# A change to a kernel

A Trainium2 kernel in raw Bass. Each change is traced through the code before it is run; then its result is given, and at the end why.

## The inputs

From the reference program:

~~~python
D_MODEL = 2048
BATCH = 1
SEQ = 256
DEPTH = 2
CTX_LEN = 256
GRID_W = 64
N_EVEN = (DEPTH + 1) // 2
N_ODD = DEPTH // 2
ADA_CHUNKS = 6
NORM_EPS = 1e-6
A_WIDTH = D_MODEL // 2
A_HEAD_DIM = 64
A_HEADS = A_WIDTH // (2 * A_HEAD_DIM)
ROPE_BASE = 10000.0
Q_BLOCK = 128
B_WIDTH = D_MODEL - A_WIDTH
B_HEAD_DIM = 64
B_HEADS = B_WIDTH // B_HEAD_DIM
DECAY_LORA = 64
ICLR_LORA = 64
GATE_LORA = 160
GN_EPS = 64e-5
B_COLS = 3 * B_WIDTH + 2 * DECAY_LORA + 2 * ICLR_LORA + GATE_LORA
IN_COLS = 3 * A_WIDTH + B_COLS
CONV_WIDTH = 31
CONV_CH = D_MODEL
D_FF = 4 * D_MODEL
kernel_name = 'hybrid_diffattn_rwkv7_conformer_dit'
~~~

The reference program's inputs, by name, type and shape:

~~~text
x: float32 [1, 256, 2048]
c: float32 [1, 2048]
ctx: float32 [1, 256, 2048]
c_ctx: float32 [2048]
ada_w: float32 [2, 2048, 12288]
ada_b: float32 [2, 12288]
norm1_g: float32 [2, 2048]
norm2_g: float32 [2, 2048]
mlp_w1: float32 [2, 2048, 8192]
mlp_w2: float32 [2, 8192, 2048]
mix_in_w: float32 [1, 2048, 6560]
mix_out_w: float32 [1, 2048, 2048]
q_norm_g: float32 [1, 64]
k_norm_g: float32 [1, 64]
lambda_q1: float32 [1, 64]
lambda_k1: float32 [1, 64]
lambda_q2: float32 [1, 64]
lambda_k2: float32 [1, 64]
subln_g: float32 [1, 128]
shift_mu: float32 [1, 3488]
decay_w0: float32 [1, 2, 1024]
decay_up: float32 [1, 2, 64, 1024]
iclr_a0: float32 [1, 2, 1024]
iclr_up: float32 [1, 2, 64, 1024]
gate_up: float32 [1, 160, 1024]
k_k: float32 [1, 1024]
k_a: float32 [1, 1024]
r_k: float32 [1, 16, 64]
gn_w: float32 [1, 1024]
gn_b: float32 [1, 1024]
conv_pw1_w: float32 [1, 2048, 4096]
conv_pw1_b: float32 [1, 4096]
conv_dw_w: float32 [1, 31, 2048]
conv_dw_b: float32 [1, 2048]
conv_ln_g: float32 [1, 2048]
conv_ln_b: float32 [1, 2048]
conv_pw2_w: float32 [1, 2048, 2048]
conv_pw2_b: float32 [1, 2048]
~~~

## The kernel

This version passes the check below. Parts that the changes do not touch are left out, as marked.

~~~python
from contextlib import ExitStack
import itertools
import numpy as np
import concourse.bass as bass
from concourse import mybir
ALU = mybir.AluOpType
ACT = mybir.ActivationFunctionType
F32 = mybir.dt.float32
F32R = mybir.dt.float32r
AX_X = mybir.AxisListType.X
P = 128
D = 2048
KT = D // P
# ... lines 14 to 16 left out
NB = 512
CHUNK = 4
NCH = KT // CHUNK
AW = 1024
HEADS = 8
HD = 64
# ... lines 23 to 34 left out
LEVELS = 6
# ... lines 36 to 80 left out
        self.eng.wait_ge(self.sem, self.base + self.n)
    def link(self, ins):
        self.inc(ins)
        self.wait()
    def enter(self, i, per):
        self.start, self.per = self.base + self.n, per
        self.base, self.n = i * per + self.start, 0
    def leave(self, trips):
        assert self.n == self.per, ("steps per iteration", self.n)
        self.base, self.n = self.start + trips * self.per, 0
def rows_of(v):
    return v.rearrange("(j p) -> j p", p=P)
P0 = dict(n1g0=0, n1g1=16, n2g0=32, n2g1=48, dwb=64, lng=80, lnb=96)
P0_ROWS = 112
P1 = dict(pw1b=0, mu=32, a0=60, kk=76, ka=84, rk=92, gnw=100, gnb=108)
P1_ROWS = 116
(C_MR, C_MK, C_MV, C_A0, C_A1, C_KK, C_KA, C_RK, C_GW, C_GB) = range(10)
C_HR, C_OR, C_OKA = 10, 13, 16
C_N = 17
# ... lines 100 to 110 stand in the diff
    def __init__(self, reg, off):
        self.reg, self.off = reg, off
    def n(self, per, c=0):
        return self.reg * per + (self.off * per + c)
    def ds(self, n, first=0):
        return bass.ds(self.reg * n + (self.off * n + first), n)
    def next(self):
        return Pass(self.reg, self.off + 1)
    def last(self):
        return Pass(self.reg, self.off - 1)
def rwkv_memory(nc):
    t = {}
    with ExitStack() as s:
        def sb(name, *shape, dt=F32):
            t[name] = s.enter_context(nc.sbuf_tensor("rw_" + name, list(shape), dt))
        sb("smask", P, 2, 4 * P)
        sb("lmask", P, LEVELS, 2, HB)
        sb("tri", P, 2, P + 1)
        sb("blk", P, P)
# ... lines 130 to 190 left out
def build_trunk(nc, a, out):
    with ExitStack() as top:
# ... lines 193 to 201 left out
        raw = sb(top, "raw", [P, NCH, CHUNK, NB])
# ... lines 203 to 230 left out
        with ExitStack() as s:
            split_hi = sb(s, "split_hi", [P, NCH, CHUNK, NB], F32R)
            split_lo = sb(s, "split_lo", [P, NCH, CHUNK, NB], F32R)
# ... lines 234 to 250 left out
            with ExitStack() as t:
                gpad = sb(t, "gpad", [P, KT, SEQ + 2 * PADW])
                cu = sb(t, "cu", [P, KT, SEQ])
        rw, at = rwkv_memory(nc)
        stage = hbuf[:, 0, :].rearrange("p (b n) -> p b n", n=NB)
        turn = hbuf[:, 1, 0:2 * NB].rearrange("p (s n) -> p s n", n=NB)
        table = lambda n: hbuf[:, 1, 2 * NB + n * P:2 * NB + (n + 1) * P].rearrange("p (t d) -> p t d", d=HD)
        cos_k, sin_k, cos_q, sin_q = table(0), table(1), table(2), table(3)
        gain_k, gain_q = table(4)[:, 0, :], table(4)[:, 1, :]
        head_k = hbuf[:, 1, 0:4 * P].rearrange("p (t n) -> p t n", n=P)
        head_q = hbuf[:, 1, 4 * P:6 * P].rearrange("p (t n) -> p t n", n=P)
        lq = hbuf[:, 1, 2 * NB + 5 * P:2 * NB + 7 * P].rearrange("p (i d) -> p i d", d=HD)
        turn_ss, turn_std = hbuf[:, 1, 4 * NB - P:4 * NB - P + 16], hbuf[:, 1, 4 * NB - P + 16:4 * NB - P + 32]
        sub, lam = hbuf[:, 1, 4 * NB - P + 32:4 * NB - P + 33], hbuf[:, 1, 4 * NB - P + 40:4 * NB - P + 48]
        raw_in = [sem(f"raw_in{c}") for c in range(NCH)]
        hi_done, lo_done = sem("hi_done"), sem("lo_done")
        pe_chunk = sem("pe_chunk")
        pe_ada = sem("pe_ada")
        ada_part = sem("ada_part")
        ada_st = sem("ada_st")
# ... lines 271 to 277 stand in the diff
        COLS = P0_ROWS + P1_ROWS + 2 * 96
        cst_in, cv_in, rows_in, x_in = sem("cst_in"), sem("cv_in"), sem("rows_in"), sem("x_in")
        init_done, sig_done, s_ready = sem("init_done"), sem("sig_done"), sem("s_ready")
        pt_ps, pt_ok = sem("pt_ps"), sem("pt_ok")
        xt_ok = sem("xt_ok")
        ADA_ORDER = [0, 4, 1, 5, 2, 6, 3, 7]
        mt_ps, cols_ok = sem("mt_ps"), sem("cols_ok")
        norm_std, norm_xn, tr_ps, tr_ts, tr_hi, tr_lo = (sem(n) for n in ("norm_std", "norm_xn", "tr_ps", "tr_ts", "tr_hi", "tr_lo"))
        norm_sq, norm_sum = sem("norm_sq"), sem("norm_sum")
        mix_ev_a, mix_ev_d = sem("mix_ev_a"), sem("mix_ev_d")
        mix_st = [sem(f"mix_st{b}") for b in range(4)]
        dve_s, act_s = sem("dve_steps"), sem("act_steps")
        bar = sem("stage_end")
        gate_in = sem("gate_in")
        out_done = sem("out_done")
        pool_go = sem("pool_go")
        w = {"in": a["mix_in_w"][0], "out": a["mix_out_w"][0], "pw1": a["conv_pw1_w"][0], "pw2": a["conv_pw2_w"][0]}
        def ada_src(layer, col):
            return a["ada_w"][layer].rearrange("(p k) n -> p k n", k=KT)[:, :, bass.ds(col, NB)]
        def weight_src(mat, col, n=NB, row=0):
            return mat[bass.ds(row, D), bass.ds(col, n)].rearrange("(k p) n -> p k n", p=P)
        def send(sp, src, n, before, between=None):
            for c in range(NCH):
                if before is not None:
                    kind, i = before
                    if kind == "product":
                        sp.wait_ge(hi_done, i * 4 + (c + 1))
                        sp.wait_ge(lo_done, i * 4 + (c + 1))
                    else:
                        sp.wait_ge(pe_ada, i * 4 + (c + 1))
                sp.dma_start(raw[:, c, :, 0:n], src[:, c * CHUNK:(c + 1) * CHUNK, :]).then_inc(raw_in[c], 16)
                if between:
                    between(c)
        def send_ada(sp, layer, col, before):
            send(sp, ada_src(layer, col), NB, before)
        def pe_ada_chunk(pe, q, b, c, acc, evicted=None):
            if c == 0 and evicted is not None:
                pe.wait_ge(ada_part, evicted)
            pe.wait_ge(raw_in[c], b * 16 + 16)
            for kk in range(CHUNK):
                mm = pe.matmul(ps[32 * kk:32 * kk + 32, ADA_ACC[acc], :], s32[:, c * CHUNK + kk, :], raw[:, c, kk, :],
                               start=(c == 0), stop=(c == NCH - 1))
            mm.then_inc(pe_ada, 1)
# ... lines 321 to 328 left out
        def act_ada(act, layer, col, q, slot, stored, acc):
            act.wait_ge(pe_ada, q * 4 + 4)
            act.wait_ge(ada_st, stored)
            nc.scalar.activation(part[:, slot, :], ps[:, ADA_ACC[acc], :], ACT.Copy).then_inc(ada_part, 1)
            act.wait_ge(ada_part, q + 1)
            act.dma_start(mod_d[layer, :, bass.ds(col, NB)], part[0:P:32, slot, :]).then_inc(ada_st, 16)
        def act_split(act, m, b, n=NB, behind=None, chunks=range(NCH)):
            for c in chunks:
# ... lines 337 to 339 left out
                nc.scalar.activation(split_hi[:, c, :, 0:n], raw[:, c, :, 0:n], ACT.Copy).then_inc(hi_done, 1)
                if behind:
                    behind(c)
        def dve_split(dve, m, chunks=range(NCH), n=NB):
            for c in chunks:
                dve_split_chunk(dve, m, c, n)
        def dve_split_chunk(dve, m, c, n=NB):
            dve.wait_ge(hi_done, m * 4 + (c + 1))
            nc.vector.tensor_tensor(split_lo[:, c, :, 0:n], raw[:, c, :, 0:n], split_hi[:, c, :, 0:n],
                                    ALU.subtract).then_inc(lo_done, 1)
        def pe_product(pe, m, groups, before_chunk=None, bank_free=None):
            for c in range(NCH):
                if before_chunk:
                    before_chunk(c)
                pe.wait_ge(hi_done, m * 4 + (c + 1))
                pe.wait_ge(lo_done, m * 4 + (c + 1))
# ... lines 356 to 370 left out
        def pe_joined(pe, m, base, before_chunk=None, bank_free=None):
            for c in range(NCH):
                if before_chunk:
                    before_chunk(c)
                pe.wait_ge(hi_done, m * 4 + (c + 1))
                pe.wait_ge(lo_done, m * 4 + (c + 1))
# ... lines 377 to 387 left out
        def pe_transposes(pe, n0, src, tiles):
            per = NB // (tiles * P)
            for i in range(KT // per):
# ... lines 391 to 393 left out
                for j in range(per):
                    for t in range(tiles):
                        k = i * per + j
                        o = (j * tiles + t) * P
                        tr = pe.transpose(ps[:, n % 4, o:o + P], src[:, t, k * P:(k + 1) * P], ident[:, :])
# ... lines 399 to 444 left out
        def act_first_split(act, c):
            act.wait_ge(raw_in[c], ADA_A * 16 + 16)
            act.wait_ge(norm_xn, 1)
            nc.scalar.activation(split_hi[:, c, :, :], raw[:, c, :, :], ACT.Copy).then_inc(hi_done, 1)
        HELD = range(NCH - 1)
# ... lines 450 to 515 left out
            steps.link(nc.vector.reciprocal(small[:, 8:8 + tiles], small[:, 4:4 + tiles]))
            for t in range(tiles):
                ins = nc.vector.tensor_scalar(xn[:, t, :], x[:, t, :], small[:, 8 + t:9 + t], None, ALU.mult)
            ins.then_inc(norm_xn, 1)
        def mod_columns(pe, n):
            for m in range(n):
                mm = pe.matmul(ps[:, 6, 32 * m:32 * m + 32], mrow[:, m, :], sel[:, :], start=True, stop=True)
            mm.then_inc(mt_ps, 1)
        def parts_of(layer, chunk):
            return 4 if (layer, chunk) in PARTED else 1
        def load_mod_rows(pool, m, layer, chunk):
            for o in range(2):
                for g in range(parts_of(layer, chunk + o)):
                    r0, col = 32 * g + 16 * o, (chunk + o) * D
                    pool.dma_start(mrow[r0:r0 + 16, m, :], rows_of(mod_d[layer, g, col:col + D])).then_inc(rows_in, 16)
        GATES = [(0, 2), (0, 5), (1, 2), (1, 5)]
        GATE_END = [sum(16 + 16 * parts_of(*x) for x in GATES[:n + 1]) for n in range(4)] + [0]
        def gate_bias(pool, l, c):
            pool.dma_start(gate[:, :], a["ada_b"][l:l + 1, c * D:(c + 1) * D].to_broadcast([P, D])).then_inc(gate_in, 16)
# ... lines 535 to 541 stand in the diff
            eng.wait_ge(bar, 4 * n)
        def mix_bank(m, lane):
            return lane + 4 * (m % 2)
        def mix_out(m):
            if m < 6:
                tts = [2, 3] if m < 2 else [0, 1, 2, 3]
                banks = [0, 2] if m < 2 else [0, 1, 2, 3]
                return [(b, qkv_d[t * P:(t + 1) * P, m * NB:(m + 1) * NB], P, 0) for b, t in zip(banks, tts)]
            res = []
            for j in range(4):
                r0 = (m - 6) * NB + j * P
                rows = min(P, B_COLS - r0)
                t0 = SEQ if m < 8 or r0 >= GL0 else 0
                res.append((j, rwkv_d[r0:r0 + rows, t0:TOK], rows, t0))
            return res
        def mix_groups(m):
            g = []
            for b, dst, rows, t0 in mix_out(m):
                if m < 6:
                    t = (2 + b // 2) if m < 2 else b
                    g.append((False, (0, NB), lambda k, t=t: mx_hi[:, k, t * P:(t + 1) * P],
                              lambda k, t=t: mx_lo[:, k, t * P:(t + 1) * P], ps[:, mix_bank(m, b), :], True))
                else:
                    g.append((True, (b * P, (b + 1) * P), lambda k, t0=t0: mx_hi[:, k, t0:TOK],
                              lambda k, t0=t0: mx_lo[:, k, t0:TOK], ps[:, mix_bank(m, b), 0:TOK - t0], True))
            return g
        def evacuated(m, bank):
# ... lines 569 to 582 stand in the diff
                M_STEPS.append(min(M_STEPS[-1] + STEP_RATE[m], ADA_M * KT))
        M_SUM = {}
        for b in range(ADA_M):
            t = next(j for j in range(len(M_STEPS)) if M_STEPS[j] >= (b + 1) * KT) + 1
            while t % NCH not in (1, 2) or t in M_SUM:
                t += 1
            M_SUM[t] = b
        M_INSIDE = M_SUM
        def load_piece(sp, n):
            b, k = divmod(n, KT)
            layer, col = mix_ada(b)
            if n >= M_BUF:
                sp.wait_ge(macc_ok, n - M_BUF + 1)
            sp.dma_start(piece[n % M_BUF], ada_src(layer, col)[:, k, :]).then_inc(piece_in[n % M_BUF], 16)
        def piece_step(dve, n):
            b, k = divmod(n, KT)
            acc, scale = macc[b % 3], s32[:, k, 0:1]
            dve.wait_ge(piece_in[n % M_BUF], 16 * (n // M_BUF + 1))
            if k == 0:
                if b >= 3:
                    dve.wait_ge(mrow_ps, b - 2)
                nc.vector.tensor_scalar(acc, piece[n % M_BUF], scale, None, ALU.mult).then_inc(macc_ok, 1)
            else:
                dve.wait_ge(macc_ok, n)
                nc.vector.scalar_tensor_tensor(out=acc, in0=piece[n % M_BUF], scalar=scale, in1=acc,
                                               op0=ALU.mult, op1=ALU.add).then_inc(macc_ok, 1)
        def sum_rows(pe, m, c, b):
            pe.wait_ge(macc_ok, (b + 1) * KT)
            if m >= 1:
                pe.wait_ge(mix_ev_a, evacuated(m - 1, c - 1))
            pe_partition_sums(pe, mix_bank(m + 1, c - 1), macc[b % 3]).then_inc(mrow_ps, 1)
        def keep_rows(act, m, c, b):
            layer, col = mix_ada(b)
            act.wait_ge(mrow_ps, b + 1)
            act.wait_ge(mrow_st, 16 * b)
            nc.scalar.activation(mline, ps[:, mix_bank(m + 1, c - 1), 0:P], ACT.Copy).then_inc(mrow_ok, 1)
            act.wait_ge(mrow_ok, b + 1)
            store_rows(act, layer, col, mline).then_inc(mrow_st, 16)
        def stored(m, bank):
            return sum(1 for n in range(m + 1) for b, *_ in mix_out(n) if b == bank)
        def stage_free(m, bank):
            if m <= 4:
                return turn_st, 32 * sum(1 for t in TURNS if t[0] < m)
            return mix_st[bank], 16 * (stored(m, bank) - stored(3, bank) - 1)
        at_cst, at_lam = sem("at_cst"), sem("at_lam")
        at_qk_in, at_v_in = sem("at_qk_in"), sem("at_v_in")
        at_sq, at_ss, at_std, at_rp = sem("at_sq"), sem("at_ss"), sem("at_std"), sem("at_rp")
        turn_st, at_head_in = sem("turn_st"), sem("at_head_in")
        at_tp, at_kT, at_qT = (sem(n) for n in ("at_tp", "at_kT", "at_qT"))
        at_sc, at_mx, at_e, at_p, at_pt, at_pT_a, at_pT_d = (sem(n) for n in ("at_sc", "at_mx", "at_e", "at_p", "at_pt", "at_pT_a", "at_pT_d"))
        at_o, at_std2, at_on, at_ot, at_y = (sem(n) for n in ("at_o", "at_std2", "at_on", "at_ot", "at_y"))
        SC_BANKS = [2, 3, 6, 7]
# ... lines 635 to 641 left out
        def turn_squares(act, n):
            m, (b0, b1) = TURNS[n]
            act.wait_ge(mix_ev_a if b0 < 2 else mix_ev_d, evacuated(m, b0))
            act.wait_ge(mix_ev_a if b1 < 2 else mix_ev_d, evacuated(m, b1))
# ... lines 646 to 740 left out
        def rwkv_pool(pool, first):
            R = rw["rkv"]
            def load_inputs(x):
                pool.wait_ge(rws["v"], x.n(1, 1))
                pool.wait_ge(rws["z_ps"], x.n(2, 2))
                pool.wait_ge(rws["a_ps"], x.n(2, 2))
                pool.sem_inc(pool_go, 1)
                for j, r0 in ((1, AW), (2, 2 * AW)):
                    pool.dma_start(R[:, j, :, 1:SEQ + 1], rwkv_d[x.ds(P, r0), :].rearrange("p (s t) -> p s t", s=2)).then_inc(rws["in"], 16)
                pool.dma_start(R[:, 0, 1, 1:SEQ + 1], rwkv_d[x.ds(P), SEQ:TOK]).then_inc(rws["in"], 16)
                pool.dma_start(rw["wup"][0:HD, :, :], a["decay_up"][0].rearrange("d r n -> r d n")[:, :, x.ds(P)]).then_inc(rws["in"], 16)
                pool.dma_start(rw["aup"][:, :], a["iclr_up"][0].rearrange("d r n -> (d r) n")[:, x.ds(P)]).then_inc(rws["in"], 16)
                pool.dma_start(rw["wup"][HD:HD + 1, :, :], a["decay_w0"][:, :, x.ds(P)]).then_inc(rws["in"], 16)
            def load_gate_up(x):
                pool.wait_ge(rws["g_ps"], x.n(1, 1))
                pool.sem_inc(pool_go, 1)
                pool.dma_start(rw["gup"][:, 0, :], a["gate_up"][0, 0:P, x.ds(P)]).then_inc(rws["gin"], 16)
                pool.dma_start(rw["gup"][0:32, 1, :], a["gate_up"][0, P:GATE, x.ds(P)]).then_inc(rws["gin"], 16)
            if first:
                load_inputs(Pass(0, 0))
                return
            stage_end(pool, 2)
            with pool.Fori(0, HEADS - 1) as i:
# ... lines 764 to 770 stand in the diff
            for j, r0 in enumerate((WL0, AL0)):
                act.dma_start(lora_in[:, j, :, 1:SEQ + 1], rwkv_d[r0:r0 + P, :].rearrange("p (s t) -> p s t", s=2)).then_inc(rws["lora"], 16)
            act.dma_start(gate_rows[:, 0, 1:SEQ + 1], rwkv_d[GL0:GL0 + P, SEQ:TOK]).then_inc(rws["lora"], 16)
            act.dma_start(gate_rows[0:32, 1, 1:SEQ + 1], rwkv_d[GL0 + P:GL0 + GATE, SEQ:TOK]).then_inc(rws["lora"], 16)
        def act_lora_squash(act):
            W = rws
            act.wait_ge(W["init"], 1)
            nc.scalar.activation(rw["th"][:, 0, :], rw["t12"][:, 0, :], ACT.Tanh).then_inc(W["cst2"], 1)
            act.wait_ge(W["cst2"], 1)
            act.dma_start(rw["th"][0:HD, 1, :], rw["th"][HD:P, 0, :]).then_inc(W["th"], 16)
            act.wait_ge(W["init"], 2)
            nc.scalar.activation(rw["sg"][:, 0, :], rw["t12"][:, 1, 0:SEQ], ACT.Sigmoid).then_inc(W["cst2"], 1)
            nc.scalar.activation(rw["sg"][0:32, 1, :], rw["t12"][0:32, 1, SEQ:TOK], ACT.Sigmoid).then_inc(W["cst2"], 1)
        def act_constant_loads(act):
            for n in ("tri", "blk", "smask", "lmask"):
                t = rw[n]
                dst = t[:, :] if n == "blk" else (t[:, :, :, :] if n == "lmask" else t[:, :, :])
                src = a[n]
                if n == "smask" or n == "tri":
                    src = src.rearrange("p (d n) -> p d n", d=2)
                if n == "lmask":
                    src = src.rearrange("p (l d n) -> p l d n", l=LEVELS, d=2)
                act.dma_start(dst, src).then_inc(rws["cst"], 16)
        def rwkv_act(act, steps, attention):
# ... lines 795 to 810 left out
            def exponentials(x, ns):
                for n in ns:
                    d, pr = n // 2, n % 2
                    act.wait_ge(W["cum_ps"], x.n(4, n + 1))
                    src = ps[:, prep_bank(x, 5 + n), 0:2 * (P + 1)].rearrange("p (t s) -> p t s", t=2)
                    nc.scalar.activation(rw["ep"][:, d, 2 * pr:2 * pr + 2, :], src, ACT.Exp, scale=-C_DECAY)
                    nc.scalar.activation(rw["en"][:, d, 2 * pr:2 * pr + 2, :], src, ACT.Exp, scale=C_DECAY).then_inc(W["cum"], 1)
# ... lines 818 to 937 left out
        def dve_lora(dve, steps, part):
# ... lines 939 to 942 left out
            def shift(dst, src, tmp, half_mu, one_mu):
                steps.link(V.tensor_tensor(tmp, src[..., 0:SEQ], src[..., 2:SEQ + 2], ALU.add))
                steps.link(V.tensor_scalar(tmp, tmp, half_mu, None, ALU.mult))
                return V.scalar_tensor_tensor(out=dst, in0=src[..., 1:SEQ + 1], scalar=one_mu, in1=tmp, op0=ALU.mult, op1=ALU.add)
# ... lines 947 to 963 left out
        def rwkv_dve(dve, steps, attention):
# ... lines 965 to 977 left out
            def shift_sum(dst, src):
                steps.inc(V.tensor_tensor(dst, src[..., 0:SEQ], src[..., 2:SEQ + 2], ALU.add))
# ... lines 980 to 982 left out
            def shift_mix(dst, src, tmp, n):
                steps.wait()
                return V.scalar_tensor_tensor(out=dst, in0=src[..., 1:SEQ + 1], scalar=cur[:, C_OR + n:C_OR + n + 1], in1=tmp,
# ... lines 986 to 1167 left out
            def scan(x, last):
                for c in range(4):
# ... lines 1170 to 1177 left out
                    src = ps[:, 3, 0:2 * HD].rearrange("p (d s) -> p d s", d=2)
                    new, old = sp[:, c % 2, :, :], sp[:, 1 - c % 2, :, :]
                    if c:
                        steps.link(V.tensor_tensor(new, src, old, ALU.add))
                        src = new
                    for d in range(2):
                        ins = V.tensor_scalar(new[:, d, :], src[:, d, :], rw["pm"][:, d, c, 0:1], None, ALU.mult)
# ... lines 1185 to 1242 left out
        def rwkv_pe(pe, attention):
            W = rws
            R = rw
# ... lines 1246 to 1272 left out
            def turn(x, n):
# ... lines 1274 to 1279 left out
                d, src = (n - 1) // 2, R["kh"] if n % 2 else R["bh"]
                for t in range(4):
                    tile = R["v"][:, t * P:(t + 1) * P] if n == 0 else src[:, d, t, :]
# ... lines 1283 to 1523 left out
        M_OUT, M_MLP0 = MIX_M, MIX_M + 4
# ... lines 1525 to 1527 left out
        B_OFF = Q_ALL
# ... lines 1529 to 1540 left out
        MROW_LOADS = sum(parts_of(l, c + o) for l, c in ((0, 3), (1, 0)) for o in range(2))
# ... lines 1542 to 1551 left out
        for t in range(NCH * 32):
            L_STEPS.append(min(L_STEPS[-1] + (2, 2, 2, 1, 3, 2, 3, 2)[t // 16 % 2 * 4 + t % NCH], ADA_L * KT))
        L_SUM = {}
        for b in range(ADA_L):
            f = next(t for t in range(NCH * 32) if L_STEPS[t + 1] >= (b + 1) * KT)
            L_SUM[-(-(f + 1) // NCH)] = b
# ... lines 1558 to 1563 left out
        def late_step(dve, n):
# ... lines 1565 to 1567 left out
            if k == 0:
                if b >= 2:
                    dve.wait_ge(mrow_ps, ADA_M + b - 1)
# ... lines 1571 to 1575 left out
        def late_sum(pe, m, b):
            i, k = divmod(m, 8)
            pe.wait_ge(macc_ok, MIX_STEPS + (b + 1) * KT)
            if k == 0:
                pe.wait_ge(res_ps, 4 * i + 3)
                pe.wait_ge(tr_ts, TR0 + 8)
            elif k < 6:
                pe.wait_ge(sum_ok, 4 * i + min(k, 4))
            else:
                pe.wait_ge(res_ps, 4 * i + 5)
            if b:
                pe.wait_ge(mrow_ok, ADA_M + b)
            pe_partition_sums(pe, L_BANK[k], lacc[:, b % 2, :]).then_inc(mrow_ps, 1)
        def late_rows(act, m, b):
            act.wait_ge(mrow_ps, ADA_M + b + 1)
            if b:
                act.wait_ge(mrow_st, 16 * (ADA_M + b))
            nc.scalar.activation(lrow, ps[:, L_BANK[m % 8], 0:P], ACT.Copy).then_inc(mrow_ok, 1)
            act.wait_ge(mrow_ok, ADA_M + b + 1)
            store_rows(act, 1, 2 * D + b * NB, lrow).then_inc(mrow_st, 16)
# ... lines 1596 to 1602 stand in the diff
                        m = 8 * i + k
                        s_w = weight_src(a["mlp_w1"][l], i * D + k * NB) if k < 4 else weight_src(a["mlp_w2"][l], (k - 4) * NB, NB, i * D)
                        send(sp, s_w, NB, src(m0 + m))
            mlp(0, M_MLP0)
            for n in range(8):
                send(sp, weight_src(w["pw1"], n // 2 * NB + n % 2 * D), NB, src(M_PW1 + n))
            for n in range(4):
                send(sp, weight_src(w["pw2"], n * NB), NB, src(M_PW2 + n))
            mlp(1, M_MLP1)
            for k in range(4):
                sp.wait_ge(res_add, 36 + k + 1)
                sp.dma_start(out[0, :, k * NB:(k + 1) * NB].rearrange("(t p) n -> p t n", p=P), hbuf[:, :, k * NB:(k + 1) * NB]).then_inc(out_done, 16)
# ... lines 1615 to 1621 stand in the diff
            pool.dma_start(hbuf[:, :, :], a["x"][0].rearrange("(t p) d -> p t d", p=P)).then_inc(rest_in, 16)
            pool.wait_ge(mrow_zero, 1)
            load_mod_rows(pool, 0, 0, 3)
            load_mod_rows(pool, 1, 1, 0)
            for j, (n, (l, c)) in enumerate(((4, (0, 5)), (20, (1, 2)), (24, (1, 5)))):
                pool.wait_ge(res_add, n)
                if n == 4:
                    pool.wait_ge(mt_ps, 1)
                    for b in range(L_BUF):
                        load_late(pool, b)
                if n == 20:
                    pool.wait_ge(mrow_st, 16 * (ADA_M + ADA_L))
                gate_bias(pool, l, c)
                for g in range(parts_of(l, c)):
                    gate_part(pool, j + 1, l, c, g)
                if n == 4:
                    for b in range(L_BUF, ADA_L * KT):
                        load_late(pool, b)
                if n == 20:
# ... lines 1641 to 1645 left out
        def act_rest(act, steps):
# ... lines 1647 to 1651 left out
            act_split(act, M_OUT, M_OUT + B_OFF, NB, lambda c: rows_high(c + 1))
            for e in range(4):
                act_split(act, M_OUT + e + 1, M_OUT + e + 1 + B_OFF, chunks=HELD if e == 3 else range(NCH))
                if e:
                    act_squares(act, steps, e - 1, e)
            def norm(q, tr0, m):
                act_squares(act, steps, 3, (4, 20, 24)[q - 1])
                act_deviation(act, steps, q)
                act_split(act, m, m + B_OFF, chunks=[NCH - 1])
                act_high(act, tr0, 2, lambda i: xa_hi[:, 2 * i:2 * i + 2, :])
            def mlp_quarter(i, m0, abase, rbase, last, squares=False):
                for k in range(8):
                    m = i * 8 + (m0 + k)
                    if not (last and k == 7):
                        act_split(act, m + 1, m + (1 + B_OFF), NB,
                                  (lambda c, r=8 * i + k: late_rows(act, r, L_SUM[r]) if c == 2 and r in L_SUM else None) if squares else None,
                                  HELD if squares and (i, k) == (Q4 - 1, 7) else range(NCH))
# ... lines 1669 to 1683 left out
            for n in range(8):
# ... lines 1685 to 1689 left out
                for j in range(4):
                    src = ps[:, 4 + 2 * (n % 2) + j // 2, (j % 2) * SEQ:(j % 2 + 1) * SEQ]
                    bias = col_of("pw1b", (n % 2) * KT + 4 * b + j)
                    if n % 2 == 0:
                        ins = nc.scalar.activation(quad(tmpa[:, :, :])[:, j, :], src, ACT.Identity, bias=bias)
                    else:
                        ins = nc.scalar.activation(gpad[:, 4 * b + j, PADW:PADW + SEQ], src, ACT.Sigmoid, bias=bias)
# ... lines 1697 to 1716 left out
            for n in range(4):
                act_split(act, M_PW2 + n + 1, M_PW2 + n + 1 + B_OFF, chunks=HELD if n == 3 else range(NCH))
# ... lines 1719 to 1723 left out
        def dve_rest(dve, steps):
# ... lines 1725 to 1740 left out
            for c in range(4):
# ... lines 1742 to 1744 left out
                dve_split_chunk(dve, M_OUT, c)
# ... lines 1746 to 1756 left out
            def norm(q, tr0, o, m):
                if q == 2:
                    dve.wait_ge(mrow_st, 16 * (ADA_M + ADA_L))
                dve_rdiag(dve, q, steps)
                dve_split_chunk(dve, m, NCH - 1)
# ... lines 1762 to 1766 left out
            def mlp_quarter(i, m0, abase, rbase, last):
                for k in range(8):
                    m = i * 8 + (m0 + k)
                    if not (last and k == 7):
                        for c in HELD if m0 == M_MLP0 and (i, k) == (Q4 - 1, 7) else range(NCH):
# ... lines 1772 to 1794 left out
            for e in range(4):
                dve_split(dve, M_OUT + e + 1, HELD if e == 3 else range(NCH))
                residual(M_OUT + e, e)
# ... lines 1798 to 1832 left out
            for n in range(8):
                if n >= 2 and n % 2 == 0:
                    gate_block(n // 2 - 1)
                for c in range(NCH):
# ... lines 1837 to 1870 left out
            for n in range(4):
                dve_split(dve, M_PW2 + n + 1, HELD if n == 3 else range(NCH))
# ... lines 1873 to 1879 left out
        def pe_rest(pe):
# ... lines 1881 to 1884 left out
            for e in range(4):
# ... lines 1886 to 1889 left out
                pe_product(pe, M_OUT + e, token_groups(e % 2, xa_hi, xa_lo), ready,
# ... lines 1891 to 1903 left out
            def mlp(m0, abase, rbase, tr0):
                for i in range(Q4):
                    for k in range(8):
                        r = 8 * i + k
                        def rows_kept(r=r):
                            if m0 == M_MLP0 and sum(1 for x in L_SUM if x < r):
                                pe.wait_ge(mrow_ok, ADA_M + sum(1 for x in L_SUM if x < r))
# ... lines 1911 to 1935 left out
            pe.wait_ge(mrow_ok, ADA_M + ADA_L)
# ... lines 1937 to 1989 left out
        def _(sp):
            sp.dma_start(cvec[:, 0, :], a["c"].rearrange("a (p k) -> p (a k)", k=KT)).then_inc(cv_in, 16)
            sp.dma_start(cvec[:, 1, :], a["c_ctx"].rearrange("(p k) -> p k", k=KT)).then_inc(cv_in, 16)
            sp.dma_start(ident[:, :], a["ident"]).then_inc(cst_in, 16)
            sp.dma_start(sel[:, :], a["sel"]).then_inc(cst_in, 16)
            sp.dma_start(x4[:, 0:2, :], a["ctx"][0].rearrange("(t p) d -> p t d", p=P)).then_inc(x_in, 16)
            sp.dma_start(x4[:, 2:4, :], a["x"][0].rearrange("(t p) d -> p t d", p=P)).then_inc(x_in, 16)
            for q in range(ADA_A):
                send_ada(sp, 0, ADA_ORDER[q] * NB, ("ada", q - 1) if q else None)
            for m in range(MIX_M):
                n = min(NB, IN_COLS - m * NB)
                def pieces(c, m=m):
                    if m == 1 and c == 0:
                        sp.wait_ge(tr_lo, 16)
                        sp.wait_ge(col_ps, ADA_A)
                        sp.wait_ge(pt_ok, 1)
                        for k in range(M_BUF):
                            load_piece(sp, k)
                    elif m > 1:
                        t = 4 * (m - 2) + c
                        for k in range(M_STEPS[t] + M_BUF, min(M_STEPS[t + 1] + M_BUF, ADA_M * KT)):
                            load_piece(sp, k)
# ... lines 2012 to 2022 stand in the diff
            pool.wait_ge(init_done, 1)
            rows = [(0, "n1g0", a["norm1_g"][0]), (0, "n1g1", a["norm1_g"][1]), (0, "n2g0", a["norm2_g"][0]),
                    (0, "n2g1", a["norm2_g"][1]), (0, "dwb", a["conv_dw_b"][0]), (0, "lng", a["conv_ln_g"][0]),
                    (0, "lnb", a["conv_ln_b"][0]), (1, "pw1b", a["conv_pw1_b"][0]),
                    (1, "mu", a["shift_mu"][0, 0:27 * P]), (1, "a0", a["iclr_a0"][0].rearrange("d n -> (d n)")),
                    (1, "kk", a["k_k"][0]), (1, "ka", a["k_a"][0]), (1, "rk", a["r_k"][0].rearrange("h n -> (h n)")),
                    (1, "gnw", a["gn_w"][0]), (1, "gnb", a["gn_b"][0])]
            for t, name, v in rows:
                r0 = (P0 if t == 0 else P1)[name]
                pool.dma_start(prow[t][r0:r0 + v.shape[0] // P, :], rows_of(v)).then_inc(rows_in, 16)
            pool.dma_start(prow[1][P1["mu"] + 27:P1["mu"] + 28, 0:32], a["shift_mu"][0:1, 27 * P:B_COLS]).then_inc(rows_in, 16)
            pool.dma_start(dwr, a["conv_dw_w"][0]).then_inc(rows_in, 16)
            for l in range(2):
                pool.dma_start(brow[l][0:96, :], rows_of(a["ada_b"][l])).then_inc(rows_in, 16)
            for src, dst in ((a["cos"], cos_k), (a["sin"], sin_k)):
                pool.dma_start(dst, src.rearrange("p (a n) -> p a n", a=4)[:, 0:2, 0:HD]).then_inc(at_cst, 16)
            pool.dma_start(gain_k, a["k_norm_g"].to_broadcast([P, HD])).then_inc(at_cst, 16)
            pool.dma_start(gain_q, a["q_norm_g"].to_broadcast([P, HD])).then_inc(at_cst, 16)
            for i, n in enumerate(("lambda_q1", "lambda_k1", "lambda_q2", "lambda_k2")):
# ... lines 2042 to 2052 left out
            for b in range(4):
                pool.wait_ge(mix_st[b], 16 * (stored(MIX_M - 1, b) - stored(3, b)))
# ... lines 2055 to 2066 left out
        def _(act):
# ... lines 2068 to 2073 left out
            for q in range(ADA_A):
# ... lines 2075 to 2097 left out
            for m in range(MIX_M):
                if m + 1 < MIX_M:
                    act_split(act, m + 1, ADA_A + m + 1, min(NB, IN_COLS - (m + 1) * NB), lambda c, m=m: rows_at(m, c))
                else:
                    for c in range(NCH):
                        rows_at(m, c)
                act.wait_ge(pe_chunk, 4 * m + 4)
                for b, dst, r, t0 in mix_out(m):
                    if b < 2:
# ... lines 2107 to 2109 left out
                        nc.scalar.activation(stage[:, b, 0:n], ps[:, mix_bank(m, b), 0:n], ACT.Copy).then_inc(mix_ev_a, 1)
                for b, dst, r, t0 in mix_out(m) if m >= 4 else []:
                    act.wait_ge(mix_ev_a if b < 2 else mix_ev_d, evacuated(m, b))
# ... lines 2113 to 2147 left out
            def attention(first_rates, first_decays, first_exponentials):
                keys(0)
                for n in range(HEADS + 1):
                    if n < HEADS:
                        exponentials(n, (0, 1, 2))
                    if n:
                        first_turned(n - 1)
                    if n == HEADS:
                        first_decays()
                    if n < HEADS:
                        exponentials(n, (3,))
                    if n:
                        squares(n - 1)
                    if n + 1 < HEADS:
                        keys(n + 1)
                    if n:
                        root(n - 1)
                    if n == 5:
                        act_lora_squash(act)
                    elif n == 3:
# ... lines 2168 to 2175 stand in the diff
            act_rest(act, steps)
        @block.vector
        def _(dve):
            steps = Steps(dve, dve_s)
            steps.inc(nc.vector.memset(s32[:, :, :], 0.0))
            steps.inc(nc.vector.memset(ones[:, :], 1.0))
            steps.inc(nc.vector.memset(epsc[:, 0:1], NORM_EPS))
            steps.inc(nc.vector.memset(epsc[:, 1:2], GN_EPS))
            steps.link(nc.vector.memset(hbuf[:, 0, 0:4 * P], 0.0))
            nc.vector.memset(small[:, :], 0.0).then_inc(init_done, 1)
            dve.wait_ge(sig_done, 1)
            dve.wait_ge(cv_in, 32)
            for i in range(2):
                nc.vector.tensor_tensor(s32[:, :, i], cvec[:, i, :], cvec[:, 2 + i, :], ALU.mult).then_inc(s_ready, 1)
            dve.wait_ge(s_ready, 2)
            steps.inc(nc.vector.tensor_tensor(cvec[:, 3, :], cvec[:, 0, :], cvec[:, 2, :], ALU.mult))
            dve_scale(dve, 0, steps, x4, xn4, 4)
            dve.wait_ge(pt_ps, 1)
            steps.inc(nc.vector.tensor_copy(pcol[:, 0, 0:P0_ROWS], ps[:, 6, 0:P0_ROWS]))
# ... lines 2195 to 2212 left out
            for m in range(MIX_M):
                for c in range(NCH):
                    if m + 1 < MIX_M:
# ... lines 2216 to 2230 left out
                for b, dst, r, t0 in mix_out(m):
                    if b >= 2:
# ... lines 2233 to 2235 left out
                        nc.vector.tensor_copy(stage[:, b, 0:n], ps[:, mix_bank(m, b), 0:n]).then_inc(mix_ev_d, 1)
# ... lines 2237 to 2311 left out
        def _(pe):
# ... lines 2313 to 2315 left out
            for q in range(ADA_A):
                for c in range(NCH):
                    pe_ada_chunk(pe, q, q, c, q % 2, q - 1 if q >= 2 else None)
# ... lines 2319 to 2334 left out
            pe_ada_columns(pe, ADA_A - 1)
            for m in range(MIX_M):
                gs = mix_groups(m)
                banks = [b for b, *_ in mix_out(m)]
                def bank_free(g, m=m, banks=banks):
# ... lines 2340 to 2343 left out
                    elif m == 1:
                        pe.wait_ge(ada_part, ADA_A)
                        pe.wait_ge(tr_ts, 16)
                    elif m > 1:
                        b = banks[g]
                        last = max((n for n in range(m - 2, -1, -2) if any(x[0] == b for x in mix_out(n))), default=None)
                        if last is not None:
                            pe.wait_ge(mix_ev_a if b < 2 else mix_ev_d, evacuated(last, b))
# ... lines 2352 to 2363 left out
                elif i < 4:
                    pe.wait_ge(at_qk_in, 32)
                else:
                    pe.wait_ge(at_head_in, 80)
                k, q = (head_k, head_q) if i == 0 else (A["k"][:, :, i * P:(i + 1) * P], A["q"][:, :, i * P:(i + 1) * P])
                if i >= 2:
                    pe.wait_ge(at_pT_a, i - 1)
                    pe.wait_ge(at_pT_d, i - 1)
                for t in range(4):
                    tr = pe.transpose(ps[:, 0, t * P:(t + 1) * P], k[:, t, :], ident[:, :])
                tr.then_inc(at_tp, 1)
                for t in range(2):
                    tr = pe.transpose(ps[:, 1, t * P:(t + 1) * P], q[:, t, :], ident[:, :])
                tr.then_inc(at_tp, 1)
            def scores(i):
                pe.wait_ge(at_kT, i + 1)
                pe.wait_ge(at_qT, i + 1)
                if i:
                    pe.wait_ge(at_e, i * 4)
# ... lines 2383 to 2390 stand in the diff
                    for k in range(4):
                        tr = pe.transpose(ps[:, k // 2, (k % 2) * SEQ + t * P:(k % 2) * SEQ + (t + 1) * P],
                                          A["p"][:, t, k * P:(k + 1) * P], ident[:, :])
                tr.then_inc(at_pt, 1)
            def values(i):
                pe.wait_ge(at_pT_a, i + 1)
                pe.wait_ge(at_pT_d, i + 1)
                pe.wait_ge(at_v_in, 16)
                if i:
                    pe.wait_ge(at_y, i)
                for t in range(2):
                    for k in range(4):
                        mm = pe.matmul(ps[:, 5, t * P:(t + 1) * P], A["pT"][:, k, t * P:(t + 1) * P], A["v"][:, k, i * P:(i + 1) * P],
                                       start=(k == 0), stop=(k == 3))
                mm.then_inc(at_o, 1)
            def outputs_turned(i):
                pe.wait_ge(at_on, i + 1)
                for t in range(2):
                    tr = pe.transpose(ps[:, 5, SEQ + t * P:SEQ + (t + 1) * P], A["on"][:, t, :], ident[:, :])
                tr.then_inc(at_ot, 1)
            def attention(first_rates, first_decays, first_norm):
                turned(0)
                for n in range(HEADS + 1):
                    if n < HEADS:
# ... lines 2415 to 2435 stand in the diff
                outputs_turned(HEADS - 1)
            rwkv_pe(pe, attention)
            pe_rest(pe)
_INS = ['x', 'c', 'ctx', 'c_ctx', 'ada_w', 'ada_b', 'norm1_g', 'norm2_g', 'mlp_w1', 'mlp_w2', 'mix_in_w', 'mix_out_w',
        'q_norm_g', 'k_norm_g', 'lambda_q1', 'lambda_k1', 'lambda_q2', 'lambda_k2', 'subln_g', 'shift_mu',
        'decay_w0', 'decay_up', 'iclr_a0', 'iclr_up', 'gate_up', 'k_k', 'k_a', 'r_k', 'gn_w', 'gn_b',
        'conv_pw1_w', 'conv_pw1_b', 'conv_dw_w', 'conv_dw_b', 'conv_ln_g', 'conv_ln_b', 'conv_pw2_w', 'conv_pw2_b']
def kernel(**inputs):
    import concourse.bacc as _bacc
    from concourse.bass_utils import run_bass_kernel_spmd as _run
    nc = _bacc.Bacc("TRN2", target_bir_lowering=False, num_devices=1)
    arrays, aps = {}, {}
    for name, v in [(n, inputs[n]) for n in _INS] + list(shape_constants().items()):
        v = np.ascontiguousarray(v)
        arrays[f"in_{name}_dram"] = v
        aps[name] = nc.dram_tensor(f"in_{name}_dram", v.shape, mybir.dt.from_np(v.dtype), kind="ExternalInput").ap()
    out = nc.dram_tensor("out_0_dram", (1, SEQ, D), F32, kind="ExternalOutput").ap()
    build_trunk(nc, aps, out)
    r = _run(nc, [arrays], core_ids=[0])
    return r.results[0]["out_0_dram"]
~~~

## The check

Each version is built for the chip and then run in the instruction-level simulator with its race detector on. The run must end, and the outputs must be finite and agree with the reference within bounds. A version can fail by a data race, a semaphore race, a deadlock, NaN or inf, wrong values, a read of memory that it has not written, or a refusal by the build. The simulator fills memory that was never written with NaN and refuses most reads of bytes that still belong to an earlier tile.

## Change 1, to the kernel above

~~~diff
--- before.py
+++ after.py
@@ -100,11 +100,11 @@
 PE_F = 5
 DIAG_SLOTS = 6
 MIX_M = 13
-ADA_A, ADA_T = 8, 1
-ADA_M, M_BUF = 16, 6
+ADA_A, ADA_T = 8, 0
+ADA_M, M_BUF = 24, 6
 ADA_L, L_BUF = 16, 3
 Q_AT = ADA_A
-Q_ALL = Q_AT + ADA_T * HEADS
+Q_ALL = Q_AT + ADA_T
 SCAN = [[0, 1, 2, 3], [1, 0, 3, 2]]
 RW_DVE = 36
 class Pass:
@@ -271,7 +271,7 @@
         col_ps = sem("col_ps")
         piece_in = [sem(f"piece_in{b}") for b in range(M_BUF)]
         mrow_zero = sem("mrow_zero")
-        PARTED = [(0, 2), (0, 3)]
+        PARTED = []
         late_in = [sem(f"late_in{b}") for b in range(L_BUF)]
         MIX_STEPS = ADA_M * KT
         macc_ok, mrow_ps, mrow_ok, mrow_st = sem("macc_ok"), sem("mrow_ps"), sem("mrow_ok"), sem("mrow_st")
@@ -535,7 +535,7 @@
         def gate_part(pool, n, l, c, g):
             pool.wait_ge(gate_in, GATE_END[n - 1] + (g + 1) * 16)
             if n == 0:
-                pool.wait_ge(ada_st, 16 * 4)
+                pool.wait_ge(mrow_st, 16 * ADA_M)
             pool.dma_start(gate[:, :], mod_d[l, g:g + 1, c * D:(c + 1) * D].to_broadcast([P, D]), accum_op=ALU.add).then_inc(gate_in, 16)
         def stage_end(eng, n):
             eng.drain().then_inc(bar, 1)
@@ -569,14 +569,16 @@
             mine = 0 if bank < 2 else 2
             return sum(1 for n in range(m + 1) for b, *_ in mix_out(n) if mine <= b < mine + 2 and (n < m or b <= bank))
         def mix_ada(b):
-            return (0, (16 + b) * NB) if b < 8 else (1, (b - 8) * NB)
+            if b < 8:
+                return 0, (16 + b) * NB
+            return (1, (b - 8) * NB) if b < 16 else (0, (b - 8) * NB)
         def pe_partition_sums(pe, bank, acc):
             for g in range(4):
                 mm = pe.matmul(ps[32 * g:32 * g + 32, bank, 0:P], ones[:, 0:32], acc[:, g * P:(g + 1) * P], start=True, stop=True)
             return mm
         def store_rows(act, layer, col, rows):
             return act.dma_start(mod_d[layer, 0, col:col + NB].rearrange("(g n) -> g n", g=4), rows[0:P:32, :])
-        STEP_RATE = [3, 1, 7, 4, 4, 8, 3, 3, 7, 7, 7, 8, 8]
+        STEP_RATE = [3, 1, 8, 6, 6, 9, 10, 10, 10, 10, 11, 12, 12]
         M_STEPS = [0]
         for m in range(MIX_M):
             for c in range(NCH):
@@ -764,7 +766,7 @@
                 load_inputs(Pass(i, 1))
                 load_gate_up(Pass(i, 0))
             gate_bias(pool, 0, 2)
-            for g in range(4):
+            for g in range(parts_of(0, 2)):
                 gate_part(pool, 0, 0, 2, g)
             load_gate_up(Pass(0, HEADS - 1))
         def act_lora_loads(act):
@@ -1596,7 +1598,7 @@
         def sync_rest(sp):
             src = lambda m: ("product", m - 1)
             for e in range(4):
-                send(sp, weight_src(w["out"], e * NB), NB, src(M_OUT + e) if e else ("ada", Q_ALL - 1))
+                send(sp, weight_src(w["out"], e * NB), NB, src(M_OUT + e))
             def mlp(l, m0):
                 for i in range(Q4):
                     for k in range(8):
@@ -1615,7 +1617,6 @@
             sp.wait_ge(out_done, 64)
         def pool_rest(pool):
             stage_end(pool, 3)
-            pool.wait_ge(ada_st, 16 * HEADS)
             pool.wait_ge(mrow_st, 16 * ADA_M)
             pool.wait_ge(ysp_hi, 4)
             pool.wait_ge(ysp_lo, 4)
@@ -2012,11 +2013,6 @@
                 send(sp, weight_src(w["in"], m * NB, n), n, ("product", m - 1) if m else ("ada", ADA_A - 1), pieces)
             for k in range(M_STEPS[4 * (MIX_M - 2)] + M_BUF, ADA_M * KT):
                 load_piece(sp, k)
-            sp.wait_ge(hi_done, 4 * MIX_M)
-            sp.wait_ge(lo_done, 4 * MIX_M)
-            with sp.Fori(0, HEADS) as i:
-                q = i + Q_AT
-                send_ada(sp, 0, i * NB + Q_AT * NB, ("ada", q - 1))
             sync_rest(sp)
         @block.gpsimd
         def _(pool):
@@ -2168,8 +2164,6 @@
                         act_constant_loads(act)
                     if n == HEADS:
                         first_exponentials()
-                    if n < HEADS:
-                        act_ada(act, 0, (n + Q_AT) * NB, n + Q_AT, 0, n * 16, 0)
                     if n == HEADS - 1:
                         first_rates()
             rwkv_act(act, steps, attention)
@@ -2383,8 +2377,6 @@
                 for n, (h, t) in enumerate([(0, 0), (0, 1), (1, 0), (1, 1)]):
                     pe.matmul(ps[:, SC_BANKS[n], :], A["qT"][h * HD:(h + 1) * HD, t * P:(t + 1) * P],
                               A["kT"][h * HD:(h + 1) * HD, :], start=True, stop=True).then_inc(at_sc, 1)
-            def weights(i, c):
-                pe_ada_chunk(pe, i + Q_AT, i + (Q_AT + MIX_M), c, 0, i + Q_AT)
             def maps_turned(i):
                 for t in range(2):
                     pe.wait_ge(at_p, i * 2 + (t + 1))
@@ -2415,21 +2407,14 @@
                         scores(n)
                     if n >= 2:
                         outputs_turned(n - 2)
-                    if n < HEADS:
-                        weights(n, 0)
-                        weights(n, 1)
                     if n:
                         maps_turned(n - 1)
-                    if n < HEADS:
-                        weights(n, 2)
                     if n == HEADS:
                         first_decays()
                     if n:
                         values(n - 1)
                     if n + 1 < HEADS:
                         turned(n + 1)
-                    if n < HEADS:
-                        weights(n, 3)
                     if n == HEADS - 1:
                         first_rates()
                 first_norm()
~~~

### Trace

1. Hunks, in order:
   - Constants: `ADA_T` 1→0, `ADA_M` 16→24, `Q_ALL` 16→8. These feed `B_OFF`, `M_STEPS` and `MIX_STEPS` (256→384).
   - `PARTED = []`: part counts of `mod_d` rows; `rows_in` and `gate_in` totals.
   - `gate_part`, n == 0: waits `mrow_st` ≥ 384 in place of `ada_st`.
   - `mix_ada`: b 16..23 map to layer 0, columns 8*NB..15*NB. `STEP_RATE` is new and moves the keys of `M_SUM`.
   - `rwkv_pool`: gate parts 4→1.
   - `sync_rest`: first send waits on `("product", 12)`.
   - `pool_rest`: drops the `ada_st` wait.
   - SP: drops the split waits and the `Fori` of eight sends into `raw`.
   - ACT attention: drops `act_ada`. PE attention: drops `weights`, which used `raw`, bank `ADA_ACC[0]` and `pe_ada`.

2. Does the `raw_in` numbering still match? Loads before the rest are 8 ada + 13 mix = 21. The first rest split uses block `M_OUT + B_OFF` = 13 + 8 = 21 and so waits for 16*21+16, the 22nd load. It matches.

3. Can the first out-weight load overwrite live `raw`? `src(13)` gives `("product", 12)`, so `send` waits `hi_done` and `lo_done` ≥ 48 + c + 1 for each chunk. Those are the two readers of product 12's raw chunk. The removed SP waits (`4 * MIX_M` = 52) are thereby covered chunk by chunk.

4. Coverage of the ada columns: a layer has 24 blocks of NB. The first phase computes 0..7 of layer 0. `mix_ada` b 0..7 gives 16..23, b 8..15 gives layer 1 blocks 0..7, b 16..23 gives layer 0 blocks 8..15. Chunks 2 and 3 of layer 0 are thus stored to row 0 only, in agreement with `parts_of` = 1. `GATE_END[0]` = 32: bias 16 plus one part 16. Consistent.

5. `M_STEPS` with the new rates (53 entries, cumulative, cap 384), at the end of each m:
   - m0 12, m1 16, m2 48, m3 72, m4 96, m5 132, m6 172
   - m7 212, m8 252, m9 292, m10 336, m11 384, m12 384

   All 384 steps get a place. Inside m10: 303, 314, 325, 336 (indices 41..44). Inside m11: 348, 360, 372, 384 (45..48).

6. Does each of the 24 blocks get a sum slot? `M_SUM` takes t = j + 1 for the first j with `M_STEPS[j] >= (b+1)*16`, then moves on to a free t with t % 4 in (1, 2). By hand:
   - b0: 16 at j8, t 9. b1: 32 at j10, 11→13. b2: 14. b3: 66 at j15, 17. b4: 84 at j18, 21. b5: 22.
   - b6: 25. b7: 26. b8: 29. b9: 30. b10: 33. b11: 34. b12: 37. b13: 38. b14: 41. b15: 42.
   - b16: j38, 45. b17: j40, 46. b18: 314 at j42, 49. b19: 325 at j43, 50.
   - b20: 336 at j44, 53. b21: 54. b22: 57. b23: 58.

7. What range of t exists? The line that forms t on PE, ACT and DVE is left out. SP prints `t = 4 * (m - 2) + c`, sending raw for m while DVE splits m-1, i.e. in DVE's pass m-2. That matches t = 4*m + c on DVE, with t 0..51. The old rates check this: their 256 is reached at j49, so b15 sits at t = 50, that is m = 12, c = 2, the last legal slot. The old table filled the loop exactly; the new one runs over. By count alone, from t = 9 to t = 50 there are 22 slots for 24 blocks.

8. Could another mapping save it? `sum_rows` takes (m, c) with bank lane `c - 1`, so c is 1 or 2 and t = 4*m + 4*s + c for some shift s. With s = 1 the largest key is 54, and 57 and 58 are still lost. With s = 2, key 9 falls at m = 0 on PE, asking for `macc_ok` ≥ 16, while DVE reaches step 16 only at the end of its m = 1. So that shift is not credible for the passing code either.

9. Could left-out code after the loop do sums outside it? `M_INSIDE = M_SUM` leaves none outside by that name. Suppose there is such code all the same. DVE begins b = 23 at step 368. `M_STEPS[46]` = 360 and `M_STEPS[47]` = 372, so that step is in t = 46: m = 11, c = 2. There `piece_step` has k == 0, b >= 3 and runs `dve.wait_ge(mrow_ps, b - 2)`, i.e. 21. The 21st increment is the sum of b20, key 53, after product 12's chunks. PE cannot finish product 12, since `pe_product` waits `lo_done` ≥ 12*4 + 4 = 52, and DVE makes that last chunk's split at m = 11, c = 3, later in its queue. DVE waits for PE and PE for DVE.

10. And with no outside sums: `mrow_ps` stops at 20 at most. DVE's wait for 21 is never met, `mrow_st` stops at 288, and the Pool waits `16 * ADA_M` = 384 in `gate_part` and `pool_rest` never pass. Both readings end in the same hang.

11. Is the early part sound up to there? b20's first step, 320, is in t = 42 (m 10, c 2) and waits `mrow_ps` ≥ 18, b17's sum at m 11, c 2. PE gets there with chunks 0 and 1 of product 11 if DVE's split precedes its piece steps in a pass; that order is left out. Should it be otherwise, the stop only comes earlier, and is again a hang.

12. Remaining places. The change removes both the writer of `ada_st`, `act_ada`, and the two waits on the Pool (64, 128), so no wait is orphaned there. Dropping `weights` removes `ada_part` increments past 8; the printed wait is `ADA_A` = 8. `late_step` waits `mrow_ps` ≥ `ADA_M + b - 1`, which follows the constant but would also starve. `macc` has three slots, unchanged. No new operand form appears.

13. Weighing: no printed line shows a new race or wrong value met first. The certain fault is that four of the 24 sums get slots 53, 54, 57 and 58, beyond the last t of 51, while DVE must have the 21st sum before it can split product 12's last chunk. The forecast is a deadlock in the mix projection.

Verdict before the run: it deadlocks (chance of passing: 6 in 100).

### Result

The version deadlocked.

~~~text
DeadlockException: Deadlock detected!
simulate(): machine quiescent with 41 timeline(s) still parked — deadlock:
  core 0 I-1016: parked on SemWait { wait: SyncWait { sync_type: semaphore, id: 121, ant_name: Some("macc_ok"), wait_mode: sem_ge_imm, wait_value: Some(369), wait_reg: None }, receive_overhead_ns: 0 }
  core 0 I-14994: parked on SemWait { wait: SyncWait { sync_type: semaphore, id: 105, ant_name: Some("lo_done"), wait_mode: sem_ge_imm, wait_value: Some(52), wait_reg: None }, receive_overhead_ns: 29 }
~~~

## Trying a fix

Step 9 found it: `macc_ok` 369 is SP's load of piece 374, `lo_done` 52 is PE's wait for product 12's last chunk; neither can come while DVE waits for the 21st sum. `STEP_RATE` must finish the blocks early enough for slots 5, 6, 9, 10 up to 49, 50.

~~~diff
--- before.py
+++ after.py
@@ -579,5 +579,5 @@
         def store_rows(act, layer, col, rows):
             return act.dma_start(mod_d[layer, 0, col:col + NB].rearrange("(g n) -> g n", g=4), rows[0:P:32, :])
-        STEP_RATE = [3, 1, 8, 6, 6, 9, 10, 10, 10, 10, 11, 12, 12]
+        STEP_RATE = [6, 8, 8, 8, 8, 8, 8, 8, 8, 8, 8, 8, 8]
         M_STEPS = [0]
         for m in range(MIX_M):
~~~

`M_STEPS` is 24 at index 4, then gains 8 per slot to 384 at index 49, so `M_SUM` gets exactly 24 keys, 5 to 50. Block b starts in DVE slot 2b + 1, after the sum that frees its accumulator. New are the sums in slots 5 and 6: an unprinted wait or shared memory may not expect them so early. A pass is likelier than not. Chance of passing: 72 in 100.

The patched version passed the check.

The pass confirms that 24 sums fit between slots 5 and 50; the patched version was not run on a chip. The patch cures the fault, giving up the change's own rates and leaving no free slot from 5 to 50. "Block b starts in DVE slot 2b + 1" holds only from b = 2: blocks 0 and 1 start in slots 0 and 2. Blocks 0 to 2 need no earlier sum. That the early slots were safe rested on left-out lines.

## Why change 1 failed

The deciding rule is the code's own waits: every sum needs a slot inside the mix loop, and a sum that frees an accumulator must not depend on work that DVE still owes behind its wait. Before the change, 16 blocks fitted, the last at t = 50. The Trainium skill's page on debugging hangs names unsatisfiable semaphore waits as a cause, so a chip would hang too (not run).

The trace in hindsight. The forecast was right, by the true cause. Steps 6 and 9 decided it. Step 12 has one false attribution: "Dropping `weights` removes `ada_part` increments past 8". `weights` only waits on `ada_part` and increments `pe_ada`; the `ada_part` increments come from `act_ada`. Step 7's "The old table filled the loop exactly" is right only about the last slot: its 16 sums used 16 of the 22 slots from 9 to 50. Steps 7 and 8 inferred the mapping t = 4*m + c, whose lines are left out; the parks fit it, and so does the pass of the patched version, whose last key is 50. The first result also settles step 11's doubt, since step 320 was passed, and step 9's doubt about sums after the loop: none could rescue the run.

To carry over. When a change adds work items to a schedule laid over a fixed loop, compute every slot key against the loop's last index. Then check that each buffer-reuse wait is met by a sum that needs none of the work which the waiting engine still owes behind that wait.
